# A change to a kernel

A Trainium2 kernel in Tile for eight cores. Each change is traced through the code before it is run; then its result is given, and at the end why.

## The inputs

From the reference program:

~~~python
D_MODEL = 2048
BATCH = 1
SEQ = 256
DEPTH = 2
CHUNK = 64
N_MIXERS = 2
N_HGRN_LAYERS = (DEPTH + 1) // 2
N_GMLP_LAYERS = DEPTH // 2
HGRN_EXPAND = 128
HGRN_HEADS = D_MODEL // HGRN_EXPAND
FORGET_DIM = HGRN_HEADS * HGRN_EXPAND
HGRN_HEAD_V = D_MODEL // HGRN_HEADS
HGRN_IN_WIDTH = 2 * FORGET_DIM + 2 * D_MODEL
GMLP_BLOCK = 128
GMLP_HALF = D_MODEL
GMLP_GROUPS = 16
GMLP_GROUP_DIM = GMLP_HALF // GMLP_GROUPS
D_FF = 4 * D_MODEL
NORM_EPS = 1e-6
kernel_name = "hgrn2_gmlp_interleaved_trunk"
_drawn_inputs = setup_float32
def setup_float32(seed: int = 0) -> dict:
    key = jax.random.key(0)
    ks = jax.random.split(key, 16)
    f32 = jnp.float32
    nrm = lambda k, shape, scale: jax.random.normal(k, shape, f32) * scale
    return {
        "x": nrm(ks[0], (BATCH, SEQ, D_MODEL), 1.0),
        "norm_mix": 1.0 + nrm(ks[1], (DEPTH, D_MODEL), 0.05),
        "norm_mlp": 1.0 + nrm(ks[2], (DEPTH, D_MODEL), 0.05),
        "final_norm": 1.0 + nrm(ks[3], (D_MODEL,), 0.05),
        "hgrn_w_in": nrm(ks[4], (N_HGRN_LAYERS, D_MODEL, HGRN_IN_WIDTH), D_MODEL ** -0.5),
        "hgrn_w_out": nrm(ks[5], (N_HGRN_LAYERS, D_MODEL, D_MODEL), D_MODEL ** -0.5),
        "hgrn_g_norm": 1.0 + nrm(ks[6], (N_HGRN_LAYERS, HGRN_HEAD_V), 0.05),
        "hgrn_lb_logits": nrm(ks[7], (DEPTH + 1, FORGET_DIM), 0.5),
        "gmlp_w_in": nrm(ks[8], (N_GMLP_LAYERS, D_MODEL, 2 * GMLP_HALF), D_MODEL ** -0.5),
        "gmlp_w_out": nrm(ks[9], (N_GMLP_LAYERS, GMLP_HALF, D_MODEL), GMLP_HALF ** -0.5),
        "gmlp_ln_gain": 1.0 + nrm(ks[10], (N_GMLP_LAYERS, GMLP_HALF), 0.05),
        "gmlp_ln_bias": nrm(ks[11], (N_GMLP_LAYERS, GMLP_HALF), 0.02),
        "gmlp_w_spatial": nrm(ks[12], (N_GMLP_LAYERS, GMLP_GROUPS, GMLP_BLOCK, GMLP_BLOCK), GMLP_BLOCK ** -0.5),
        "gmlp_b_spatial": 1.0 + nrm(ks[13], (N_GMLP_LAYERS, GMLP_GROUPS, GMLP_BLOCK), 0.1),
        "mlp_w1": nrm(ks[14], (DEPTH, D_MODEL, D_FF), D_MODEL ** -0.5),
        "mlp_w2": nrm(ks[15], (DEPTH, D_FF, D_MODEL), D_FF ** -0.5),
    }
def setup_float32(seed=0):
    import zlib
    import numpy as np
    out = dict(_drawn_inputs(seed))
    spreads = {}
    factors = {'gmlp_ln_gain': 3.694, 'gmlp_ln_bias': 8.0}
    for name, (base, spread) in spreads.items():
        noise = np.random.default_rng([zlib.crc32(name.encode()), seed]).standard_normal(out[name].shape)
        drawn = base * np.exp(spread * noise) if base else spread * noise
        out[name] = __import__('jax').numpy.asarray(drawn.astype(out[name].dtype))
    for name, factor in factors.items():
        out[name] = (out[name] * factor).astype(out[name].dtype)
    return out
def setup_inputs():
    return {k: jnp.asarray(v).astype(jnp.bfloat16) for k, v in setup_float32(0).items()}
~~~

## The kernel

This version passes the check below. Parts that the changes do not touch are left out, as marked.

~~~python
from concourse import mybir, masks
import concourse.bass as bass
import heapq
ACT = mybir.ActivationFunctionType
OP = mybir.AluOpType
F32 = mybir.dt.float32
BF16 = mybir.dt.bfloat16
I32 = mybir.dt.int32
AX = mybir.AxisListType
EPS = 1e-6
C8 = ("core_a", "core_b", "hbm")
def input_shard_spec():
# ... lines 13 to 25 left out
def kernel(tc, ins, outs):
# ... lines 27 to 29 left out
    V, S, P, T = nc.vector, nc.scalar, nc.gpsimd, nc.tensor
    DEP = mybir.DependencyInfo(mybir.DependencyClass.Sync, mybir.DependencyReason.DATA)
    wq = []
    st = {"sem": 0, "sm": 0, "pace": 4, "hold": False, "w": 0}
    pend = []
    def pump(n=1, gate=None):
        for _ in range(min(n, len(pend))):
            _, out_ap, in_ap, small = pend.pop(0)
            d = nc.sync.dma_start(out=out_ap, in_=in_ap)
            if small:
                continue
            if len(wq) >= st["pace"]:
                tc.add_manual_dep(d.ins, wq[-st["pace"]].ins.name, DEP, reason="pace")
            if gate is not None:
                tc.add_manual_dep(d.ins, gate.ins.name, DEP, reason="gate")
                gate = None
            wq.append(d)
    def need(key):
        while any(e[0] == key for e in pend):
            pump()
    def wdma(out_ap, in_ap, key=None, small=False):
        pend.append((key, out_ap, in_ap, small))
    mmul = T.matmul
    with (
        tc.sbuf_pool(name="wp", bufs=1) as wp,
        tc.sbuf_pool(name="act", bufs=1) as ap,
        tc.psum_pool(name="ps", bufs=1) as pp,
        tc.manual_schedule(),
    ):
        def mm():
            return pp.tile([128, 512], F32, name="mm", tag="mm", bufs=5)
        def sm():
            return pp.tile([128, 512], F32, name="sm", tag="sm", bufs=3)
        def smb():
            return pp.tile([128, 1024], BF16, name="smb", tag="sm", bufs=3)
        S.preload_act_table_set("natural_log_exp_and_others")
        rmx = ap.tile([18, 128], BF16, name="rmx")
# ... lines 67 to 74 stand in the diff
        R_MLP, R_LB, R_GN, R_LNG = 0, 4, 10, 11
        S.dma_start(out=rows[4:10, :], in_=ins["hgrn_lb_logits"][:, :].rearrange("l (m p) -> (l m) p", p=128))
        S.dma_start(out=rows[0:4, :], in_=ins["norm_mlp"][:, :].rearrange("l (m p) -> (l m) p", p=128))
        S.dma_start(out=rows[10:11, :], in_=ins["hgrn_g_norm"][:, :])
        S.dma_start(out=rows[11:13, :], in_=ins["gmlp_ln_gain"][:, :].rearrange("l (m p) -> (l m) p", p=128))
        w_in = wp.tile([128, 4, 16, 256], BF16, name="w_in", tag="W", bufs=3)
        def load_wo(src, name, ks=range(0, 16, 4), t=None):
            if t is None:
                t = wp.tile([128, 16, 256], BF16, name=name, tag="WO", bufs=2)
            for k in ks:
                wdma(t[:, k:k + 4, :], src[0, 128 * k:128 * (k + 4), :].rearrange("(k p) f -> p k f", p=128), name)
            return t
        def load_w1(l):
            t = wp.tile([128, 16, 1024], BF16, name=f"w1_{l}", tag="W", bufs=3)
            for c in range(0, 1024, 256):
                for k in range(0, 16, 4):
                    wdma(t[:, k:k + 4, c:c + 256],
                         ins["mlp_w1"][l, 128 * k:128 * (k + 4), c:c + 256].rearrange("(k p) f -> p k f", p=128), ("w1", l, c // 256))
            return t
        def load_w2(l):
            t = wp.tile([128, 8, 2048], BF16, name=f"w2_{l}", tag="W", bufs=3)
            for c in range(0, 2048, 256):
                for k in range(0, 8, 4):
                    wdma(t[:, k:k + 4, c:c + 256],
# ... lines 99 to 105 stand in the diff
                    wdma(xo[:, hf, :], ins["x"][0, 128 * hf:128 * hf + 128, bass.ds(pid * 256, 256)], small=True)
            for k in range(0, 16, 4):
                wdma(w_in[:, qi, k:k + 4, :],
                     ins["hgrn_w_in"][0, 128 * k:128 * (k + 4), bass.ds(pid * 256 + 2048 * qo, 256)].rearrange("(k p) f -> p k f", p=128))
        pump(99)
# ... lines 111 to 115 left out
        lnb = ap.tile([128, 256], BF16, name="lnb")
        wdma(lnb[:], ins["gmlp_ln_bias"][0:1, :].broadcast_to([128, 256]), small=True)
        grow = ap.tile([128, 256], BF16, name="grow")
# ... lines 119 to 125 stand in the diff
        onesb = ap.tile([128, 512], BF16, name="onesb")
        V.memset(onesb[:], 1.0)
        onesf = ap.tile([128, 128], F32, name="onesf")
        V.memset(onesf[:], 1.0)
        epst = ap.tile([128, 1], F32, name="epst")
        V.memset(epst[:], EPS)
# ... lines 132 to 135 left out
        identf = ap.tile([128, 128], F32, name="identf")
        V.tensor_copy(out=identf[:], in_=identb[:])
        def halves(t):
            return [t[:, 2048 * hf:2048 * hf + 2048].rearrange("p (r f) -> p r f", r=8) for hf in range(2)]
        xs_t = [ap.tile([128, 4096], BF16, name=f"xs{i}") for i in range(3)]
        xs = [halves(t) for t in xs_t]
        xT = xs_t[1][:].rearrange("p (k t) -> p k t", k=16)
        xsm = [ap.tile([128, 8, 2], F32, name=f"xsm{i}") for i in range(11)]
        shared = [t[:] for t in xs_t] + [t[:] for t in xsm]
        with tc.collective(replica_groups=[list(range(8))], shared_outs=shared, sems=40) as cc:
            def ag(dst, src, **how):
                s = cc.sems[st["sem"]]
                st["sem"] += 1
                inc = cc.remote_dma_broadcast_einops(dst, src, remote_sem=s, **(how or {"repeat": "R p f -> S p R f"}))
                cc.wait_inc(s, inc, acquire=[dst])
# ... lines 151 to 161 left out
            def bc_row(col, dst, eng=None):
                dg = ap.tile([128, 128], F32, name="dg", tag="dg", bufs=2)
                V.tensor_scalar(out=dg[:], in0=identf[:], scalar1=col, scalar2=None, op0=OP.mult)
                p_ = sm()
# ... lines 166 to 170 left out
            hp = hp_cm.__enter__()
            Et = [hp.tile([128, 2, 8, 128], BF16, name=f"Et{hf}") for hf in range(2)]
            for hf in range(2):
                V.memset(Et[hf][:], 0.0)
            def warm_up(n):
                warm = sm() if st["w"] else mm()
                for _ in range(n):
                    T.matmul(warm[:, 0:512], lhsT=onesb[:, 0:128], rhs=onesb[:], start=True, stop=True)
            warm_up(4)
            prx = smb()
            T.transpose(prx[:, 0:16], rmx[0:16, :], identb[0:16, 0:16])
            pmx = ap.tile([128, 16], F32, name="pmx")
            V.tensor_copy(out=pmx[:], in_=prx[:, 0:16])
            pmx1 = ap.tile([128, 2], F32, name="pmx1")
            def g_mix(l, m):
                return pmx1[:, m:m + 1]
# ... lines 187 to 216 stand in the diff
            lbe = ap.tile([128, 3, 2], F32, name="lbe")
            lbs = ap.tile([128, 2], F32, name="lbs")
# ... lines 219 to 237 stand in the diff
                V.tensor_tensor(out=lbm[:], in0=lbm[:], in1=lg[2], op=OP.max)
                for j in range(3):
                    P.tensor_tensor(out=lbe[:, j, :], in0=lg[j], in1=lbm[:], op=OP.subtract)
                S.activation(out=lbe[:], in_=lbe[:], func=ACT.Exp)
                P.tensor_tensor(out=lbs[:], in0=lbe[:, 0, :], in1=lbe[:, 1, :], op=OP.add)
                P.tensor_tensor(out=lbs[:], in0=lbs[:], in1=lbe[:, 2, :], op=OP.add)
# ... lines 244 to 249 stand in the diff
                px = smb()
                for m in range(2):
                    for hf in range(2):
                        T.transpose(px[:, 256 * m + 128 * hf:256 * m + 128 * hf + 128], xo[:, hf, 128 * m:128 * m + 128], identb[:])
                S.activation(out=h0[:].rearrange("p m t -> p (m t)"), in_=px[:, 0:512], func=ACT.Copy)
# ... lines 255 to 286 stand in the diff
                (P if hf else V).tensor_tensor(out=bp[:, :, SL[hf]], in0=b[:, :, SL[hf]], in1=u[:, :, SL[hf]], op=OP.add)
            def decay(hf, i2):
                t0 = 128 * hf
                n = 32 * (i2 + 1)
                D = hp.tile([128, 2, 2, 128], F32, name="D", tag="D", bufs=2)
                r = b[:, :, t0 + 32 * i2 + 7:t0 + 32 * i2 + 24:16].unsqueeze(3).to_broadcast([128, 2, 2, n])
# ... lines 293 to 303 stand in the diff
                sl = SL[hf]
                (P if hf else V).tensor_tensor(out=A1[:, :, sl], in0=b[:, :, sl], in1=Lq[:, :, sl], op=OP.subtract)
            def q_arg2(hf):
                sl = SL[hf]
                V.tensor_tensor(out=A2[:, :, sl].rearrange("p h (i j) -> p h i j", j=16), in0=A1[:, :, sl].rearrange("p h (i j) -> p h i j", j=16),
                                in1=b[:, :, 128 * hf + 7:128 * hf + 128:16].unsqueeze(3).to_broadcast([128, 2, 8, 16]), op=OP.subtract)
            def q_exp(hf):
                S.activation(out=A2[:, :, SL[hf]], in_=A2[:, :, SL[hf]], func=ACT.Exp)
            def q_tilde(hf):
# ... lines 313 to 323 stand in the diff
                psc = sm()
                for h in range(2):
                    for i in range(8):
                        T.matmul(psc[:, 128 * h + 16 * i:128 * h + 16 * i + 16], lhsT=Et[hf][:, h, i, :],
                                 rhs=qt[:, h, 128 * hf + 16 * i:128 * hf + 16 * i + 16], start=True, stop=True)
                V.copy_predicated(out=sct[hf][:].rearrange("p h t -> p (h t)"), mask=cmask[:].rearrange("p h t -> p (h t)").bitcast(I32), data=psc[:, 0:256])
# ... lines 330 to 435 stand in the diff
            class Task:
                def __init__(self, gen, at):
                    self.gen, self.done, self.val = gen, False, None
# ... lines 439 to 449 left out
            def spend(us):
                clk["t"] += us
                run_due()
# ... lines 453 to 459 left out
            def kslice(t, kt):
                return t[:, kt // 2, 128 * (kt % 2):128 * (kt % 2) + 128]
            def sumsq(h, sl):
# ... lines 463 to 465 left out
                p_ = sm()
# ... lines 467 to 475 left out
            def rsqrt_col(ss):
                r = ms_eps(ss)
                q = ap.tile([128, 1], F32, name="rsq", tag="rsq", bufs=8)
                P.tensor_tensor(out=q[:], in0=r[:], in1=mhalf[:], op=OP.pow)
                return q
            def out_proj_pe(W, src):
                need("w_out" if W is w_out else "wgo")
                pw = [mm(), mm()]
                for m in range(2):
                    for kt in range(16):
                        mmul(pw[m][:, 0:128], lhsT=W[:, kt, 128 * m:128 * m + 128], rhs=kslice(src, kt), start=(kt == 0), stop=(kt == 15))
                    spend(1.05)
                return pw
            def out_proj_post(pw, hold, holdg, gain, hf, hnew, dst, after):
                sl = SL[hf]
# ... lines 491 to 498 stand in the diff
                yield 2.0
                t = yield from sumsq(hnew, sl)
                yield 6.0
# ... lines 502 to 505 left out
            def s2_row(r, hf):
                s2 = ap.tile([128, 128], F32, name="s2", tag="s2", bufs=2)
                dg = ap.tile([128, 128], F32, name="dg", tag="dg", bufs=2)
                V.tensor_scalar(out=dg[:], in0=identf[:], scalar1=r[:], scalar2=None, op0=OP.mult)
                for m in range(2):
                    P.tensor_scalar(out=h1g[:, m, SL[hf]], in0=h1[:, m, SL[hf]], scalar1=g_mix(1, m), scalar2=None, op0=OP.mult)
                yield 1.5
                p_ = sm()
                T.matmul(p_[:, 0:128], lhsT=onesf[:], rhs=dg[:], start=True, stop=True)
                S.activation(out=s2[:], in_=p_[:, 0:128], func=ACT.Copy)
                return s2
            def mlp_up(W, src):
                aT = ap2.tile([128, 8, 128], BF16, name="aT", tag="aT", bufs=2)
                def evac(f, n, p_):
# ... lines 520 to 537 stand in the diff
                for c in range(8):
                    need(("w2", 0, c))
                ptf = pt[:].rearrange("p s f -> p (s f)")
                groups = [((0,), (1,))] + [((2, 3),)] + [(tuple(range(c, c + 4)),) for c in (4, 8)] + [((12, 13),), ((14, 15),)]
                for gi in part:
                    banks = [(cts, mm()) for cts in groups[gi]]
                    n = 0
                    if len(banks) == 2:
                        for k in range(8):
                            for cts, p_ in banks:
                                mmul(p_[:, 0:128], lhsT=W[:, k, 128 * cts[0]:128 * cts[0] + 128], rhs=aT[:, k, :], start=(k == 0), stop=(k == 7))
                        spend(1.05)
                    else:
                        cts, p_ = banks[0]
                        for j, ct in enumerate(cts):
                            for k in range(8):
                                mmul(p_[:, 128 * j:128 * j + 128], lhsT=W[:, k, 128 * ct:128 * ct + 128], rhs=aT[:, k, :], start=(k == 0), stop=(k == 7))
                            if j % 2 == 1:
                                spend(1.05)
                    for bi, (cts, p_) in enumerate(banks):
                        w = 128 * len(cts)
                        o = ptf[:, 128 * cts[0]:128 * cts[0] + w]
                        if (gi + bi) % 2 == 0:
                            S.activation(out=o, in_=p_[:, 0:w], func=ACT.Copy)
                        else:
                            V.tensor_copy(out=o, in_=p_[:, 0:w])
            def new_ptk():
                return ap2.tile([128, 8, 128], BF16, name="ptk", tag="ptk", bufs=2)
            def fin_down(aT, pt, part, s0, n, eng):
                W = w2[1][:].rearrange("p k (s m f) -> p k s m f", s=8, m=2)
                for c in range(s0, s0 + n):
                    need(("w2", 1, c))
                p_ = mm()
# ... lines 571 to 580 left out
            def rs_sum(rs, s2, on_pe):
                sm_ = ap2.tile([128, 2, 128], F32, name="rsum", tag="rsum", bufs=1)
                s2b = s2[:].unsqueeze(1).to_broadcast([128, 2, 128])
                if on_pe:
                    p_ = sm()
# ... lines 586 to 592 left out
            h1 = ap.tile([128, 2, 256], F32, name="h1", tag="h", bufs=3)
            h1g = ap.tile([128, 2, 256], F32, name="h1g", tag="hgp3", bufs=1)
            tk1 = []
            for hf in range(2):
                pw = out_proj_pe(w_out, xs[0][hf])
                tk1.append(spawn(out_proj_post(pw, h0, h0g, lambda m: g_mlp(0, m), hf, h1, xs[2][hf], s2_row)))
# ... lines 599 to 603 left out
            for qi, qo in enumerate((1, 0)):
                for k in range(0, 16, 4):
                    wdma(wg[:, qi, k:k + 4, :],
                         ins["gmlp_w_in"][0, 128 * k:128 * (k + 4), bass.ds(pid * 256 + 2048 * qo, 256)].rearrange("(k p) f -> p k f", p=128), ("wg", qi))
# ... lines 608 to 615 stand in the diff
                sl = SL[hf]
                a2a(xs[1][hf], pt[:])
                yield 3.4
                s2 = join(tk1[hf])
                sm_ = rs_sum(xs[1][hf], s2, hf == 0)
                yield 1.5 if hf == 0 else 2.6
                hg = ap.tile([128, 256], BF16, name="hg", tag="hg", bufs=4)
                for m in range(2):
                    V.scalar_tensor_tensor(out=hg[:, 128 * m:128 * m + 128], in0=sm_[:, m, :], scalar=g_mix(1, m), in1=h1g[:, m, sl], op0=OP.mult, op1=OP.add)
                ag(xs[0][hf], hg[:])
                V.tensor_tensor(out=h2[:, :, sl], in0=sm_[:], in1=h1[:, :, sl], op=OP.add)
                yield 0.5
                t = yield from sumsq(h2, sl)
                for m in range(2):
                    P.tensor_scalar(out=h2g[:, m, sl], in0=h2[:, m, sl], scalar1=g_mlp(1, m), scalar2=None, op0=OP.mult)
                yield 3.0
                return rsqrt_col(small_recv(t, 1)[:])
            def new_pt():
                return ap2.tile([128, 8, 256], BF16, name="pt", tag="pt", bufs=1)
# ... lines 635 to 649 left out
            def gmlp_in(hf, rc):
                src = xs[0][hf]
# ... lines 652 to 671 left out
            def gmlp_mix(hf, rc, pv, pu, u_ready):
# ... lines 673 to 679 left out
                dg = ap.tile([128, 128], F32, name="dg", tag="dg", bufs=2)
                V.tensor_scalar(out=dg[:], in0=identf[:], scalar1=rc[:], scalar2=None, op0=OP.mult)
                yield 0.6
                p_ = sm()
# ... lines 684 to 716 left out
            def tok_major(r, hf):
                p_ = sm()
# ... lines 719 to 753 left out
            def store(hf, t):
                sr = ap.tile([128, 1], F32, name="fss", tag="fss", bufs=2)
                V.tensor_reduce(out=sr[:], in_=t.rearrange("p r n -> p (r n)"), axis=AX.X, op=OP.add)
# ... lines 757 to 759 left out
                for r0 in (0, 4):
                    for p in range(2):
                        src = dpart(1, hf, p)[:, r0:r0 + 4, :]
                        if (r0, p) == (4, 0):
                            S.activation(out=ot[:, r0:r0 + 4, p, :], in_=src, func=ACT.Copy, scale=rc[:])
                        else:
# ... lines 766 to 787 stand in the diff
            fin_down(aA, p1, 1, 0, 4, V)
            join(kgB)
            gout(1)
            fin_down(aA, p0, 0, 4, 4, S)
            k1 = spawn(post1(0, p0, 0, ssf[0]))
            run_due()
# ... lines 794 to 800 stand in the diff
            fin_down(aB, p0, 0, 0, 4, S)
            fin_down(aB, p0, 0, 4, 4, V)
            k1 = spawn(post1(1, p0, 0, ssf[1]))
            run_due()
            fin_down(aB, p1, 1, 0, 4, S)
            fin_down(aB, p1, 1, 4, 2, S)
            fin_down(aB, p1, 1, 6, 2, V)
# ... lines 808 to 812 left out
~~~

## The check

Each version is built for the chip and then run in the instruction-level simulator with its race detector on. The run must end, and the outputs must be finite and agree with the reference within bounds. A version can fail by a data race, a semaphore race, a deadlock, NaN or inf, wrong values, a read of memory that it has not written, or a refusal by the build. The simulator fills memory that was never written with NaN and refuses most reads of bytes that still belong to an earlier tile. Tile gives a tile its slot at its first write; tiles of one tag take their slots in the order in which the code first writes them, while other ready work may be reordered; a deadlock over slots is found when the kernel is built. The race detector takes semaphore waits and drains, with what follows from them, as order. Queue order serves between TensorE's matmuls and transposes, except in the row-tile case below; on another engine it does not order a compute instruction's write after an earlier compute instruction's read, whatever the distance. It also counts as data races, when nothing orders them, two engines on one PSUM bank and 32-partition quadrant, reads included; two matmuls from different row tiles of one tiling mode into one bank and quadrant; and two Pool instructions in which different Q7 cores both read or both write the same 16 partitions, the cores being counted from each operand's start partition. A wait on an engine's compute instruction covers its earlier compute instructions. Most reads of SBUF or PSUM bytes last written under another tensor's name are refused, padding included.

## Change 1, to the kernel above

~~~diff
--- before.py
+++ after.py
@@ -67,8 +67,8 @@
         S.dma_start(out=rmx[0:16, :], in_=ins["norm_mix"][0, :].rearrange("(k p) -> k p", p=128))
         xf_t = wp.tile([128, 16384], BF16, name="xf", tag="W", bufs=3)
         xf = xf_t[:, 0:4096].rearrange("p (c h f) -> p c h f", c=2, h=2)
-        for ch in range(2):
-            for hf in range(2):
+        for hf in range(2):
+            for ch in range(2):
                 wdma(xf[:, ch, hf, :], ins["x"][0, 128 * hf:128 * hf + 128, 1024 * ch:1024 * ch + 1024])
         pump(99)
         rows = ap.tile([32, 128], BF16, name="rows")
@@ -99,7 +99,7 @@
                          ins["mlp_w2"][l, 128 * k:128 * (k + 4), c:c + 256].rearrange("(k p) f -> p k f", p=128), ("w2", l, c // 256))
             return t
         xo = ap.tile([128, 2, 256], BF16, name="xo")
-        for qi, qo in enumerate((1, 0, 3, 2)):
+        for qi, qo in enumerate((1, 0, 2, 3)):
             if qi == 2:
                 wdma(rmx[16:18, :], ins["norm_mix"][1, bass.ds(pid * 256, 256)].rearrange("(k p) -> k p", p=128), small=True)
                 for hf in range(2):
@@ -119,7 +119,7 @@
         wdma(grow[:], ins["final_norm"][:].rearrange("(o f) -> o f", o=1).broadcast_to([128, 256]), small=True)
         w1 = [load_w1(0), None]
         w2 = [load_w2(0), None]
-        pump(4 + 4 + 8)
+        pump(999)
         identb = ap.tile([128, 128], BF16, name="identb")
         masks.make_identity(nc, identb[:])
         hp_cm = tc.sbuf_pool(name="hg", bufs=1)
@@ -187,30 +187,6 @@
             ssp = ap.tile([128, 2, 2], F32, name="ssp")
             par = ap.tile([128, 13], F32, name="par")
             pr = sm()
-            for n, (ch, hf) in enumerate(((0, 0), (0, 1), (1, 0), (1, 1))):
-                px = smb()
-                for k in range(8):
-                    T.transpose(px[:, 128 * k:128 * k + 128], xf[:, ch, hf, 128 * k:128 * k + 128], identb[:])
-                dst = xT[:, 8 * ch:8 * ch + 8, 128 * hf:128 * hf + 128]
-                pxv = px[:].rearrange("p (k t) -> p k t", k=8)
-                warm_up(1)
-                gx = pmx[:, 8 * ch:8 * ch + 8].unsqueeze(2).to_broadcast([128, 8, 128])
-                V.tensor_tensor(out=dst, in0=pxv, in1=gx, op=OP.mult)
-                junk = ap.tile([128, 1024], BF16, name="junk", tag="junk", bufs=1)
-                S.activation(out=junk[:], in_=xf[:, ch, hf, :], func=ACT.Square, accum_out=ssp[:, hf, ch:ch + 1])
-                if n == 2:
-                    T.matmul(pr[:, 0:13], lhsT=rows[0:13, :], rhs=identb[0:13, 0:13], start=True, stop=True)
-                    S.activation(out=par[:], in_=pr[:, 0:13], func=ACT.Copy)
-            os_ = [ap.tile([128, 256], BF16, name=f"os{hf}") for hf in range(2)]
-            sct = [hp.tile([128, 2, 128], BF16, name=f"sct{hf}") for hf in range(2)]
-            for hf in range(2):
-                P.memset(sct[hf][:], 0.0)
-            cmask = ap.tile([128, 2, 128], F32, name="cmask")
-            P.memset(cmask[:], 1.0)
-            P.affine_select(out=cmask[:], in_=cmask[:], compare_op=OP.is_ge, fill=0.0, base=0,
-                            pattern=[[0, 2], [1, 128]], channel_multiplier=-1)
-            h0 = ap.tile([128, 2, 256], F32, name="h0", tag="h", bufs=3)
-            h0g = ap.tile([128, 2, 256], F32, name="h0g", tag="hgp", bufs=1)
             rc0 = ap.tile([128, 2], F32, name="rc0")
             rsb0 = ap.tile([128, 256], F32, name="rsb0")
             lbm = ap.tile([128, 2], F32, name="lbm")
@@ -219,19 +195,21 @@
             lb = ap.tile([128, 2], F32, name="lb")
             oml = ap.tile([128, 2], F32, name="oml")
             SL = [slice(0, 128), slice(128, 256)]
-            def rs0_chain():
-                P.tensor_tensor(out=rc0[:], in0=ssp[:, :, 0], in1=ssp[:, :, 1], op=OP.add)
-                S.activation(out=rc0[:], in_=rc0[:], func=ACT.Ln, bias=epst[:], scale=1.0 / 2048)
-                S.activation(out=rc0[:], in_=rc0[:], func=ACT.Exp, scale=-0.5)
+            def rc_chain(hf):
+                P.tensor_tensor(out=rc0[:, hf:hf + 1], in0=ssp[:, hf, 0:1], in1=ssp[:, hf, 1:2], op=OP.add)
+                S.activation(out=rc0[:, hf:hf + 1], in_=rc0[:, hf:hf + 1], func=ACT.Ln, bias=epst[:], scale=1.0 / 2048)
+                S.activation(out=rc0[:, hf:hf + 1], in_=rc0[:, hf:hf + 1], func=ACT.Exp, scale=-0.5)
+            def rc_diag(hf):
+                dg = ap.tile([128, 128], F32, name="dg", tag="dg", bufs=2)
+                V.tensor_scalar(out=dg[:], in0=identf[:], scalar1=rc0[:, hf:hf + 1], scalar2=None, op0=OP.mult)
+                return dg
+            def rc_row(hf, dg):
                 p_ = sm()
-                dgs = []
-                for hf in range(2):
-                    dg = ap.tile([128, 128], F32, name="dg", tag="dg", bufs=2)
-                    V.tensor_scalar(out=dg[:], in0=identf[:], scalar1=rc0[:, hf:hf + 1], scalar2=None, op0=OP.mult)
-                    dgs.append(dg)
-                for hf in range(2):
-                    T.matmul(p_[:, SL[hf]], lhsT=onesf[:], rhs=dgs[hf][:], start=True, stop=True)
-                V.tensor_copy(out=rsb0[:], in_=p_[:, 0:256])
+                T.matmul(p_[:, 0:128], lhsT=onesf[:], rhs=dg[:], start=True, stop=True)
+                if hf == 0:
+                    S.activation(out=rsb0[:, SL[hf]], in_=p_[:, 0:128], func=ACT.Copy)
+                else:
+                    V.tensor_copy(out=rsb0[:, SL[hf]], in_=p_[:, 0:128])
             def params():
                 lg = [par[:, R_LB + 2 * j:R_LB + 2 * j + 2] for j in range(3)]
                 V.tensor_tensor(out=lbm[:], in0=lg[0], in1=lg[1], op=OP.max)
@@ -244,6 +222,36 @@
                 P.tensor_tensor(out=lbs[:], in0=lbs[:], in1=mone[:].to_broadcast([128, 2]), op=OP.pow)
                 P.tensor_tensor(out=lb[:], in0=lbe[:, 0, :], in1=lbs[:], op=OP.mult)
                 P.tensor_scalar(out=oml[:], in0=lb[:], scalar1=-1.0, scalar2=1.0, op0=OP.mult, op1=OP.add)
+            dgs = [None, None]
+            for n, (ch, hf) in enumerate(((0, 0), (1, 0), (0, 1), (1, 1))):
+                px = smb()
+                for k in range(8):
+                    T.transpose(px[:, 128 * k:128 * k + 128], xf[:, ch, hf, 128 * k:128 * k + 128], identb[:])
+                dst = xT[:, 8 * ch:8 * ch + 8, 128 * hf:128 * hf + 128]
+                pxv = px[:].rearrange("p (k t) -> p k t", k=8)
+                warm_up(1)
+                gx = pmx[:, 8 * ch:8 * ch + 8].unsqueeze(2).to_broadcast([128, 8, 128])
+                V.tensor_tensor(out=dst, in0=pxv, in1=gx, op=OP.mult)
+                junk = ap.tile([128, 1024], BF16, name="junk", tag="junk", bufs=1)
+                S.activation(out=junk[:], in_=xf[:, ch, hf, :], func=ACT.Square, accum_out=ssp[:, hf, ch:ch + 1])
+                if n == 1:
+                    rc_chain(0)
+                if n == 2:
+                    T.matmul(pr[:, 0:13], lhsT=rows[0:13, :], rhs=identb[0:13, 0:13], start=True, stop=True)
+                    S.activation(out=par[:], in_=pr[:, 0:13], func=ACT.Copy)
+                    params()
+                    dgs[0] = rc_diag(0)
+            rc_chain(1)
+            os_ = [ap.tile([128, 256], BF16, name=f"os{hf}") for hf in range(2)]
+            sct = [hp.tile([128, 2, 128], BF16, name=f"sct{hf}") for hf in range(2)]
+            for hf in range(2):
+                P.memset(sct[hf][:], 0.0)
+            cmask = ap.tile([128, 2, 128], F32, name="cmask")
+            P.memset(cmask[:], 1.0)
+            P.affine_select(out=cmask[:], in_=cmask[:], compare_op=OP.is_ge, fill=0.0, base=0,
+                            pattern=[[0, 2], [1, 128]], channel_multiplier=-1)
+            h0 = ap.tile([128, 2, 256], F32, name="h0", tag="h", bufs=3)
+            h0g = ap.tile([128, 2, 256], F32, name="h0g", tag="hgp", bufs=1)
             def g_mlp(l, m):
                 return par[:, R_MLP + 2 * l + m:R_MLP + 2 * l + m + 1]
             def own_columns():
@@ -255,32 +263,52 @@
                 pr = sm()
                 T.matmul(pr[:, 0:2], lhsT=rmx[0:18, :], rhs=identb[0:18, 16:18], start=True, stop=True)
                 S.activation(out=pmx1[:], in_=pr[:, 0:2], func=ACT.Copy)
+            def own_gain():
                 for m in range(2):
                     P.tensor_scalar(out=h0g[:, m, :], in0=h0[:, m, :], scalar1=g_mlp(0, m), scalar2=None, op0=OP.mult)
             def ht(name, dt=F32):
-                tag = {"A1": "fs", "A2": "e1", "gs": "M1"}.get(name, name)
-                return hp.tile([128, 2, 256], dt, name=name, tag=tag, bufs=1)
-            def mms(ps, q_, kts, nh, hf=None, h0_=0):
+                return hp.tile([128, 2, 256], dt, name=name, tag=name, bufs=1)
+            def proj(ps, q_, kts, hf, heads):
                 for kt in kts:
-                    for h in range(h0_, h0_ + nh):
-                        rhs = xT[:, kt, :] if hf is None else xT[:, kt, SL[hf]]
-                        o = ps[h][:, 0:256] if hf is None else ps[0][:, 128 * h:128 * h + 128]
-                        mmul(o, lhsT=w_in[:, q_, kt, 128 * h:128 * h + 128], rhs=rhs, start=(kt == 0), stop=(kt == 15))
+                    for h in heads:
+                        o = ps[h][:, 0:128] if len(ps) == 2 else ps[0][:, 128 * h:128 * h + 128]
+                        mmul(o, lhsT=w_in[:, q_, kt, 128 * h:128 * h + 128], rhs=xT[:, kt, SL[hf]], start=(kt == 0), stop=(kt == 15))
+            def evac(dst, ps, hf):
+                sl = SL[hf]
+                if len(ps) == 2:
+                    for h in range(2):
+                        V.tensor_tensor(out=dst[:, h, sl], in0=ps[h][:, 0:128], in1=rsb0[:, sl], op=OP.mult)
+                else:
+                    V.tensor_tensor(out=dst[:, :, sl], in0=ps[0][:, 0:256].rearrange("p (h t) -> p h t", h=2),
+                                    in1=rsb0[:, sl].unsqueeze(1).to_broadcast([128, 2, 128]), op=OP.mult)
             def mmi(ps, kts, hf):
                 for kt in kts:
-                    mmul(ps[:, 0:256], lhsT=xT[:, kt, SL[hf]], rhs=w_in[:, 3, kt, :], start=(kt == 0), stop=(kt == 15))
+                    mmul(ps[:, 0:256], lhsT=xT[:, kt, SL[hf]], rhs=w_in[:, 2, kt, :], start=(kt == 0), stop=(kt == 15))
             fs, e1, L1, M1, b, u = [ht(n) for n in ("fs", "e1", "L1", "M1", "b", "u")]
             bp = u
-            qs, qc, A1, A2 = [ht(n) for n in ("qs", "qc", "A1", "A2")]
+            qs, qc = [ht(n) for n in ("qs", "qc")]
+            A1, A2, gs = fs, e1, M1
             Lq = qc
             qt = ht("qt", BF16)
-            gs, gc = [ht(n) for n in ("gs", "gc")]
+            gc = ht("gc")
             Lg = gc
             vt = hp.tile([128, 2, 256], BF16, name="vt")
             kd = hp.tile([128, 2, 128], BF16, name="kd")
             kdt = hp.tile([128, 2, 128], BF16, name="kdt")
             SA = hp.tile([128, 2, 128], BF16, name="SA")
             qi_ = hp.tile([128, 2, 128], BF16, name="qi_")
+            def f_evac(hf):
+                sl = SL[hf]
+                evac(fs, pf[hf], hf)
+                V.tensor_scalar(out=fs[:, :, sl], in0=fs[:, :, sl], scalar1=-9.9, scalar2=None, op0=OP.max)
+            def f_logs(hf):
+                sl = SL[hf]
+                S.activation(out=e1[:, :, sl], in_=fs[:, :, sl], func=ACT.Exp, scale=-1.0)
+                S.activation(out=L1[:, :, sl], in_=e1[:, :, sl], func=ACT.Ln, bias=1.0)
+                P.tensor_tensor(out=u[:, :, sl], in0=fs[:, :, sl], in1=L1[:, :, sl], op=OP.add)
+            def f_logs2(hf):
+                for h in range(2):
+                    S.activation(out=M1[:, h, SL[hf]], in_=e1[:, h, SL[hf]], func=ACT.Ln, bias=1.0, scale=lb[:, h:h + 1])
             def scans(hf):
                 for h in range(2):
                     V.tensor_tensor_scan(out=b[:, h, SL[hf]], data0=M1[:, h, SL[hf]], data1=L1[:, h, SL[hf]], initial=0.0, op0=OP.add, op1=OP.subtract)
@@ -293,11 +321,12 @@
                 q_ = bp[:, :, t0:t0 + n].unsqueeze(2).to_broadcast([128, 2, 2, n])
                 V.tensor_tensor(out=D[:, :, :, 0:n], in0=r, in1=q_, op=OP.subtract)
                 return lambda: S.activation(out=Et[hf][:, :, 2 * i2:2 * i2 + 2, 0:n], in_=D[:, :, :, 0:n], func=ACT.Exp)
-            def q_silu(hf):
-                sl = SL[hf]
-                for h in range(2):
-                    V.tensor_tensor(out=qs[:, h, sl], in0=pq[h][:, sl], in1=rsb0[:, sl], op=OP.mult)
+            def q_evac(hf):
+                sl = SL[hf]
+                evac(qs, pq[hf], hf)
                 V.tensor_scalar(out=qc[:, :, sl], in0=qs[:, :, sl], scalar1=-40.0, scalar2=None, op0=OP.max)
+            def q_logs(hf):
+                sl = SL[hf]
                 S.activation(out=qc[:, :, sl], in_=qc[:, :, sl], func=ACT.Exp, scale=-1.0)
                 S.activation(out=Lq[:, :, sl], in_=qc[:, :, sl], func=ACT.Ln, bias=1.0)
             def q_arg1(hf):
@@ -313,11 +342,12 @@
                 sl = SL[hf]
                 for h in range(2):
                     V.scalar_tensor_tensor(out=qt[:, h, sl], in0=qs[:, h, sl], scalar=oml[:, h:h + 1], in1=A2[:, h, sl], op0=OP.mult, op1=OP.mult)
-            def gate(hf, pg):
-                sl = SL[hf]
-                V.tensor_tensor(out=gs[:, :, sl], in0=pg[:, 0:256].rearrange("p (h t) -> p h t", h=2),
-                                in1=rsb0[:, sl].unsqueeze(1).to_broadcast([128, 2, 128]), op=OP.mult)
+            def g_evac(hf):
+                sl = SL[hf]
+                evac(gs, pg[hf], hf)
                 V.tensor_scalar(out=gc[:, :, sl], in0=gs[:, :, sl], scalar1=-40.0, scalar2=None, op0=OP.max)
+            def g_logs(hf):
+                sl = SL[hf]
                 S.activation(out=gc[:, :, sl], in_=gc[:, :, sl], func=ACT.Exp, scale=-1.0)
                 S.activation(out=Lg[:, :, sl], in_=gc[:, :, sl], func=ACT.Ln, bias=1.0)
             def scores(hf):
@@ -330,106 +360,125 @@
             def vout(hf, pv):
                 S.activation(out=vt[:, hf, :], in_=pv[:, 0:256], func=ACT.Copy, scale=rc0[:, hf:hf + 1])
             def attend(hf):
-                po = mm()
+                po = sm()
                 for h in range(2):
                     T.matmul(po[:, 128 * h:128 * h + 128], lhsT=vt[:, hf, 128 * h:128 * h + 128], rhs=sct[hf][:, h, :], start=True, stop=(hf == 0))
                     if hf == 1:
                         T.matmul(po[:, 128 * h:128 * h + 128], lhsT=SA[:, h, :], rhs=qi_[:, h, :], start=False, stop=True)
                 sq = hp.tile([128, 256], BF16, name="sq", tag="sq", bufs=2)
                 S.activation(out=sq[:], in_=po[:, 0:256], func=ACT.Square)
-                t1 = hp.tile([128, 2, 128], F32, name="t1", tag="t1", bufs=1)
-                V.scalar_tensor_tensor(out=t1[:], in0=po[:, 0:256].rearrange("p (h t) -> p h t", h=2), scalar=par[:, R_GN:R_GN + 1], in1=gs[:, :, SL[hf]], op0=OP.mult, op1=OP.mult)
-                return sq, t1
-            def onorm(hf, sq, t1, act=(None, None), dve=(None, None)):
-                run = lambda f: f() if f else None
+                return po, sq
+            def norm_log(sq):
                 pb = sm()
                 T.matmul(pb[:, 0:256], lhsT=onesb[:, 0:128], rhs=sq[:], start=True, stop=True)
                 Lo = hp.tile([128, 2, 128], F32, name="Lo", tag="Lo", bufs=1)
                 S.activation(out=Lo[:].rearrange("p h t -> p (h t)"), in_=pb[:, 0:256], func=ACT.Ln, bias=epst[:], scale=1.0 / 128)
-                run(dve[0])
-                run(act[0])
+                return Lo
+            def gated(hf, po):
+                t1 = hp.tile([128, 2, 128], F32, name="t1", tag="t1", bufs=1)
+                V.scalar_tensor_tensor(out=t1[:], in0=po[:, 0:256].rearrange("p (h t) -> p h t", h=2), scalar=par[:, R_GN:R_GN + 1], in1=gs[:, :, SL[hf]], op0=OP.mult, op1=OP.mult)
+                return t1
+            def norm_exp(hf, Lo):
                 V.scalar_tensor_tensor(out=Lo[:], in0=Lo[:], scalar=0.5, in1=Lg[:, :, SL[hf]], op0=OP.mult, op1=OP.add)
                 S.activation(out=Lo[:], in_=Lo[:], func=ACT.Exp, scale=-1.0)
-                run(dve[1])
-                o = V.tensor_tensor(out=os_[hf][:].rearrange("p (h t) -> p h t", h=2), in0=t1[:], in1=Lo[:], op=OP.mult)
+            def o_out(hf, t1, Lo):
+                V.tensor_tensor(out=os_[hf][:].rearrange("p (h t) -> p h t", h=2), in0=t1[:], in1=Lo[:], op=OP.mult)
                 ag(xs[0][hf], os_[hf][:])
-                if hf == 0:
-                    pump(6, o)
             st["w"] = 1
-            pf = [mm(), mm()]
-            mms(pf, 0, range(0, 13), 2)
-            rs0_chain()
-            mms(pf, 0, range(13, 16), 2)
-            params()
-            pq = [mm(), mm()]
-            mms(pq, 1, range(0, 8), 2)
+            A, B = 0, 1
+            K16 = range(16)
+            pf, pq, pg = [None, None], [None, None], [None, None]
+            pf[A] = [mm(), mm()]
+            proj(pf[A], 0, range(12), A, (0, 1))
+            rc_row(A, dgs[0])
+            proj(pf[A], 0, range(12, 16), A, (0, 1))
+            f_evac(A)
+            f_logs(A)
+            f_logs2(A)
+            dgs[1] = rc_diag(B)
+            pf[B] = [mm()]
+            proj(pf[B], 0, K16, B, (0,))
+            rc_row(B, dgs[1])
+            proj(pf[B], 0, K16, B, (1,))
+            scans(A)
+            pq[A] = [mm(), mm()]
+            proj(pq[A], 1, K16, A, (0, 1))
+            f_evac(B)
+            q_evac(A)
+            q_logs(A)
+            ex = [decay(A, 0), decay(A, 1)]
+            f_logs(B)
+            q_arg1(A)
+            q_arg2(A)
+            for e in ex:
+                e()
+            q_exp(A)
+            ex = [decay(A, 2), decay(A, 3)]
+            ex[0]()
+            f_logs2(B)
+            ex[1]()
+            q_tilde(A)
+            scans(B)
+            pq[B] = [mm()]
+            proj(pq[B], 1, K16, B, (0,))
+            own_columns()
+            piA = mm()
+            mmi(piA, K16, A)
+            vout(A, piA)
+            scores(A)
+            proj(pq[B], 1, K16, B, (1,))
+            poA, sqA = attend(A)
+            q_evac(B)
+            exB = [decay(B, 0), decay(B, 1)]
+            exB[0]()
+            pg[A] = [mm(), mm()]
+            proj(pg[A], 3, range(12), A, (0, 1))
+            LoA = norm_log(sqA)
+            proj(pg[A], 3, range(12, 16), A, (0, 1))
+            q_logs(B)
+            q_arg1(B)
+            own_gain()
             for h in range(2):
-                V.tensor_tensor(out=fs[:, h, :], in0=pf[h][:, 0:256], in1=rsb0[:], op=OP.mult)
-            V.tensor_scalar(out=fs[:], in0=fs[:], scalar1=-9.9, scalar2=None, op0=OP.max)
-            S.activation(out=e1[:], in_=fs[:], func=ACT.Exp, scale=-1.0)
-            S.activation(out=L1[:], in_=e1[:], func=ACT.Ln, bias=1.0)
-            for h in range(2):
-                S.activation(out=M1[:, h, :], in_=e1[:, h, :], func=ACT.Ln, bias=1.0, scale=lb[:, h:h + 1])
-            for hf in range(2):
-                P.tensor_tensor(out=u[:, :, SL[hf]], in0=fs[:, :, SL[hf]], in1=L1[:, :, SL[hf]], op=OP.add)
-            mms(pq, 1, range(8, 16), 2)
-            own_columns()
-            scans(0)
-            scans(1)
-            q_silu(0)
-            for i2 in range(4):
-                decay(0, i2)()
-            q_arg1(0)
-            q_arg2(0)
-            q_exp(0)
-            pgA = mm()
-            mms([pgA], 2, range(16), 1, 0, 0)
-            mms([pgA], 2, range(16), 1, 0, 1)
-            gate(0, pgA)
-            piA = mm()
-            mmi(piA, range(16), 0)
-            q_tilde(0)
-            vout(0, piA)
-            q_silu(1)
-            scores(0)
-            pgB = mm()
-            mms([pgB], 2, range(12), 1, 1, 0)
-            q_arg1(1)
-            decay(1, 0)()
-            ex = [decay(1, 1)]
-            sqA = attend(0)
-            def kd_exp(h):
                 S.activation(out=kd[:, h, :], in_=bp[:, h, 0:128], func=ACT.Exp, scale=-1.0, bias=b[:, h, 127:128])
-            kd_exp(0)
-            mms([pgB], 2, range(12, 16), 1, 1, 0)
-            mms([pgB], 2, range(0, 4), 1, 1, 1)
-            onorm(0, *sqA, act=(lambda: ex[0](), None), dve=(lambda: q_arg2(1), lambda: ex.append(decay(1, 2))))
-            kd_exp(1)
-            q_exp(1)
-            ex[1]()
-            S.activation(out=A1[:, :, SL[1]], in_=A1[:, :, SL[1]], func=ACT.Exp)
-            mms([pgB], 2, range(4, 16), 1, 1, 1)
-            decay(1, 3)()
-            q_tilde(1)
-            gate(1, pgB)
+            g_evac(A)
+            g_logs(A)
+            t1A = gated(A, poA)
+            exB[1]()
+            norm_exp(A, LoA)
+            exB.append(decay(B, 2))
+            o_out(A, t1A, LoA)
+            exB[2]()
+            q_arg2(B)
+            q_exp(B)
+            decay(B, 3)()
+            S.activation(out=A1[:, :, SL[B]], in_=A1[:, :, SL[B]], func=ACT.Exp)
+            q_tilde(B)
             piB = mm()
-            mmi(piB, range(0, 8), 1)
+            mmi(piB, range(0, 8), B)
             pk = smb()
             for h in range(2):
                 T.transpose(pk[:, 128 * h:128 * h + 128], kd[:, h, :], identb[:])
             V.tensor_copy(out=kdt[:].rearrange("p h s -> p (h s)"), in_=pk[:, 0:256])
-            V.tensor_tensor(out=qi_[:], in0=qs[:, :, SL[1]], in1=A1[:, :, SL[1]], op=OP.mult)
-            mmi(piB, range(8, 16), 1)
-            vout(1, piB)
-            scores(1)
+            V.tensor_tensor(out=qi_[:], in0=qs[:, :, SL[B]], in1=A1[:, :, SL[B]], op=OP.mult)
+            mmi(piB, range(8, 16), B)
+            vout(B, piB)
+            pg[B] = [mm()]
+            proj(pg[B], 3, K16, B, (0,))
+            scores(B)
             pS = sm()
             for h in range(2):
                 T.matmul(pS[:, 128 * h:128 * h + 128], lhsT=kdt[:, h, :], rhs=vt[:, 0, 128 * h:128 * h + 128], start=True, stop=True)
             for h in range(2):
                 V.tensor_scalar(out=SA[:, h, :], in0=pS[:, 128 * h:128 * h + 128], scalar1=oml[:, h:h + 1], scalar2=None, op0=OP.mult)
-            warm_up(5)
-            sqB = attend(1)
-            onorm(1, *sqB)
+            proj(pg[B], 3, range(8), B, (1,))
+            poB, sqB = attend(B)
+            proj(pg[B], 3, range(8, 16), B, (1,))
+            LoB = norm_log(sqB)
+            g_evac(B)
+            g_logs(B)
+            t1B = gated(B, poB)
+            norm_exp(B, LoB)
+            o_out(B, t1B, LoB)
             S.preload_act_table_set("gelu_and_others")
             clk = {"t": 0.0, "n": 0}
             heap = []
@@ -491,8 +540,6 @@
                 hg = ap.tile([128, 256], BF16, name="hg", tag="hg", bufs=4)
                 for m in range(2):
                     o = V.scalar_tensor_tensor(out=hg[:, 128 * m:128 * m + 128], in0=pw[m][:, 0:128], scalar=gain(m), in1=holdg[:, m, sl], op0=OP.mult, op1=OP.add)
-                if hnew is h1:
-                    pump(2 if hf == 0 else 99, o)
                 ag(dst, hg[:])
                 for m in range(2):
                     V.tensor_tensor(out=hnew[:, m, sl], in0=pw[m][:, 0:128], in1=hold[:, m, sl], op=OP.add)
@@ -520,18 +567,24 @@
                     r = ap2.tile([128, 256], F32, name="rl", tag="rl", bufs=2)
                     S.activation(out=r[:, 0:128 * n], in_=p_[:, 0:128 * n], func=ACT.Relu)
                     V.tensor_tensor(out=aT[:, f:f + n, :].rearrange("p a t -> p (a t)"), in0=r[:, 0:128 * n], in1=r[:, 0:128 * n], op=OP.mult)
-                for f in range(8):
-                    if f % 2 == 0 or f == 7:
-                        p_ = mm()
-                    need(("w1", 0 if W is w1[0] else 1, f // 2))
-                    o = 128 * (f % 2) if f < 6 else 0
-                    for kt in range(16):
-                        mmul(p_[:, o:o + 128], lhsT=W[:, kt, 128 * f:128 * f + 128], rhs=kslice(src, kt), start=(kt == 0), stop=(kt == 15))
-                    if f >= 6:
-                        evac(f, 1, p_)
-                    elif f % 2 == 1:
-                        evac(f - 1, 2, p_)
-                    spend(1.05)
+                def quarter(c):
+                    need(("w1", 0 if W is w1[0] else 1, c))
+                    for f in (2 * c, 2 * c + 1):
+                        if f % 2 == 0 or f == 7:
+                            p_ = mm()
+                        o = 128 * (f % 2) if f < 6 else 0
+                        for kt in range(16):
+                            mmul(p_[:, o:o + 128], lhsT=W[:, kt, 128 * f:128 * f + 128], rhs=kslice(src, kt), start=(kt == 0), stop=(kt == 15))
+                        if f >= 6:
+                            evac(f, 1, p_)
+                        elif f % 2 == 1:
+                            evac(f - 1, 2, p_)
+                        spend(1.05)
+                return aT, quarter
+            def mlp_up_all(W, src):
+                aT, q = mlp_up(W, src)
+                for c in range(4):
+                    q(c)
                 return aT
             def mlp_down(aT, pt, part):
                 W = w2[0]
@@ -608,8 +661,7 @@
             wgo = load_wo(ins["gmlp_w_out"], "wgo")
             w1[1] = load_w1(1)
             w2[1] = load_w2(1)
-            if not st["hold"]:
-                pump(999)
+            pump(999)
             h2 = ap.tile([128, 2, 256], F32, name="h2", tag="h", bufs=3)
             h2g = ap.tile([128, 2, 256], F32, name="h2g", tag="hgp", bufs=1)
             def post0(hf, pt):
@@ -766,22 +818,32 @@
                             V.tensor_scalar(out=ot[:, r0:r0 + 4, p, :], in0=src, scalar1=rc[:], scalar2=None, op0=OP.mult)
                     (S if r0 else nc.sync).dma_start(out=out[0, 128 * hf:128 * hf + 128, 256 * r0:256 * r0 + 1024], in_=ot[:, r0:r0 + 4, :, :].rearrange("p r m f -> p (r m f)"))
             ssf = [ap.tile([128, 2], F32, name=f"ssf{hf}") for hf in range(2)]
-            aA = mlp_up(w1[0], xs[2][0])
+            aA, qA = mlp_up(w1[0], xs[2][0])
+            qA(0)
+            qA(1)
+            aB, qB = mlp_up(w1[0], xs[2][1])
+            qB(0)
+            qA(2)
+            qB(1)
+            qA(3)
             spawn(gparams())
             pA = new_pt()
-            mlp_down(aA, pA, range(6))
+            mlp_down(aA, pA, range(3))
+            qB(2)
+            mlp_down(aA, pA, range(3, 6))
             k0A = spawn(post0(0, pA))
             run_due()
-            aB = mlp_up(w1[0], xs[2][1])
+            qB(3)
+            pB = new_pt()
+            mlp_down(aB, pB, range(3))
             kgA = gmlp_in(0, join(k0A))
-            pB = new_pt()
-            mlp_down(aB, pB, range(4))
+            mlp_down(aB, pB, (3,))
             join(kgA)
             gout(0)
             mlp_down(aB, pB, (4, 5))
             k0B = spawn(post0(1, pB))
             run_due()
-            aA = mlp_up(w1[1], xs[2][0])
+            aA = mlp_up_all(w1[1], xs[2][0])
             kgB = gmlp_in(1, join(k0B))
             p0, p1 = new_ptk(), new_ptk()
             fin_down(aA, p0, 0, 0, 4, S)
@@ -794,7 +856,7 @@
             fin_down(aA, p1, 1, 4, 4, V)
             k2 = spawn(post1(0, p1, 1, ssf[0]))
             run_due()
-            aB = mlp_up(w1[1], xs[2][1])
+            aB = mlp_up_all(w1[1], xs[2][1])
             join(k1)
             kS = spawn(store(0, join(k2)))
             p0, p1 = new_ptk(), new_ptk()
~~~

### Trace

1. Hunks in order.
 - xf loads: the two loops swap; same four slices of `xf`.
 - w_in: order (1, 0, 2, 3) in place of (1, 0, 3, 2).
 - `pump(999)` in place of `pump(4 + 4 + 8)`: all of w1_0 and w2_0 is queued early (tag W, bufs=3).
 - The transpose loop moves below `params`, ordered (0,0), (1,0), (0,1), (1,1); `rs0_chain` splits into `rc_chain`, `rc_diag`, `rc_row` (tags dg, sm).
 - `own_gain` splits off; `mms` becomes `proj` and `evac`; A1, A2, gs become names of fs, e1, M1.
 - The mixer is reissued by halves; `attend` takes its bank from sm instead of mm.
 - `pump` calls leave `onorm` and `out_proj_post`; the later `pump(999)` loses its `hold` test.
 - `mlp_up` returns `(aT, quarter)`; the A and B quarters interleave, and `pB` (tag pt, bufs=1) is written before `gmlp_in(0)`.

2. w_in indices. `for qi, qo in enumerate((1, 0, 2, 3))` puts column block 2 in w_in[2] and block 3 in w_in[3]. Previously the gate read index 2 holding block 3, and `mmi` read index 3 holding block 2. Now `proj(pg[A], 3, ...)` reads block 3 and `mmi` has `w_in[:, 2, kt, :]`, block 2. The `qi == 2` loads of rmx[16:18] and xo are still made. Consistent.

3. Does the early `pump(999)` deadlock over tag W? First writes run xf, w_in, w1_0, w2_0; with three slots w2_0 waits for xf, whose transposes and Square reads are traced later. The sync queue then stands at w2_0's first DMA. The xf readers need the xf loads, rmx[0:16] (ScalarE queue), identb and pmx. rmx[16:18], lnb and grow entered `pend` before w2 and leave first. So no printed reader of xf needs a transfer behind w2_0. The pace dependency points only to earlier DMAs. The second `pump(999)` has this shape in both versions, as `hold` starts False: it queues w2_1 before the readers of w1_0 are traced. Whether `tc.collective` puts a wait on the sync queue at entry is not in the printed lines; none is visible, so this stays a small residue.

4. Transpose loop and parameters. n=0 is (ch 0, hf 0), n=1 is (1, 0); after n=1 both `ssp[:, 0, 0:1]` and `ssp[:, 0, 1:2]` are written, and `rc_chain(0)` reads exactly those. After n=3 both values for hf 1 exist, and `rc_chain(1)` follows. At n=2 `pr` is filled and copied to `par`, then `params()` reads par; lbm, lbe, lbs, lb and oml are created above it. GpSimd gets only SBUF operands there. Is `pr` stuck for a slot? Its first write comes after px of n=2; the earlier px are freed by the V multiply of their own trip. Closed.

5. `rc_row` writes `rsb0[:, 0:128]` on ScalarE, later `rsb0[:, 128:256]` on VectorE. `f_evac(A)` follows `rc_row(A)`, and `f_evac(B)` follows `rc_row(B)`. dg has two slots, and dgs[0] and dgs[1] are the only two live. No unwritten read.

6. Accumulation groups. With two banks, `proj` interleaves heads 0 and 1 in separate banks. With one bank, pf[B] runs kt 0..15 of head 0 in columns 0:128, and only then head 1 in 128:256. The Trainium skill's PSUM page says a first matmul clears the bits of the whole bank but not the data; head 0 is finished by then, so its sums survive. pq[B] and pg[B] go the same way: pg[B] head 1 breaks at kt 8 for `attend(B)`, which uses another bank. piB breaks at kt 8 likewise, with its own bank. `evac` comes after both heads, each time with one PSUM input.

7. mm slots, five. pf[A] 2, pf[B] 1, pq[A] 2 make five. The sixth, pq[B], needs pf[A], read by `f_evac(A)` already issued. piA takes pf[A]'s other bank. pg[A] needs pf[B] (`f_evac(B)`) and pq[A] (`q_evac(A)`), both issued before. piB takes pq[A]'s second bank, and pg[B] a bank freed by `vout(A)` or `q_evac(B)`, both issued before. No wait points forward.

8. sm slots, three. poA is held from `attend(A)` to `gated(A, poA)`; between them only the `pb` of `norm_log` is written. For B: psc, pS, poB, pb, where psc and pS are freed by the V reads issued before poB and pb need slots. pk is read by V at once. Closed.

9. Aliases by half. A1=fs: `q_arg1(A)` writes fs[A] after `f_logs(A)` read it. A2=e1: `q_arg2(A)` writes e1[A] after `f_logs2(A)`; `f_logs2(B)` reads only e1[B]. gs=M1: `g_evac(A)` comes after `scans(A)`, `g_evac(B)` after `scans(B)`. These are one tile now, so no read crosses tile names, and Tile carries the write-after-read waits.

10. D slots, two. decay(A,0) and (A,1), their Exps, then (A,2) and (A,3); `ex[1]()` precedes decay(B,0). decay(B,2) comes after `exB[0]()`, and decay(B,3) after `exB[1]()`. Et[A] holds four pairs before `scores(A)`, and Et[B] four before `scores(B)`. A1[B] is exponentiated only after `q_arg2(B)` read it; qi_ then reads the result. kd, kdt and SA are each written before use; sct is cleared by `P.memset` before `copy_predicated`.

11. `own_columns` now runs between the heads of pq[B]; `own_gain` follows it, after par, and fills h0g before `out_proj_post` reads it. `pmx1` is written before `g_mix` is used. Closed.

12. Shared memory. xT is xs_t[1], which peers overwrite with `a2a(xs[1][hf], ...)`. A peer reaches that only after its `mlp_up` has this core's xs[2][0], sent after out_proj of A. That follows every `proj` and `mmi` on TensorE, whose matmuls, by the skill's TensorE page, complete in program order. The remote overwrite stays behind the reads.

13. MLP quarters. In `quarter(c)` f = 2c is even, so `p_` is always assigned; c=3 takes a second bank at f=7. Trips: c=0 evacuates f 0 and 1 together; c=3 evacuates 6 and 7 singly. The local `evac` takes (f, n, p_) and hides the outer one only there. `qB(0)` reads xs[2][1]: is its gather issued? The post task for hf 1 has no yield before `ag(dst, hg[:])`, and qA(0), qA(1) call `spend(1.05)` four times, each running due tasks. The start time in `spawn` is left out, but nothing printed delays it. Peers' rewrite of xs[2][1] waits on this core's B a2a, after qB(3).

14. aT has two slots: aA and aB. The third, for w1[1], comes after `mlp_down(aA, pA, range(3, 6))`. pt has one: pB's first write follows `spawn(post0(0, pA))`, `run_due()` and qB(3), so the a2a that reads pA, the first act of `post0`, is issued and the slot can come free. Parts 0..2, 3, 4..5 of pB are covered once each, all before `post0(1, pB)`. `gmlp_in` needs nothing from pB. w1_1 waits for qB(3), which does not need w1_1.

15. Weighing: no certain fault. Residues are the left-out entry of the collective against the early w2_0 DMA, and the left-out `spawn` timing. The riskiest new access is w2_0's write into xf's slot. It is closed by tag W's slot release, with no xf reader depending on later sync work. The forecast is a pass.

Verdict before the run: it passes the check (chance of passing: 77 in 100).

### Result

The version passed the check.

## Why change 1 passed

A near version deadlocked:

~~~text
concourse.bass_interp.DeadlockException: Deadlock detected!
Tile A2_346 (needed by I-490, InstTensorTensor from kernel.py::337) is waiting for a slot of tag 'e1' of pool 'hg' (bufs=1); all of that tag's slots are held by e1_338.
If the tiles on a line above must be live at the same time, raise bufs= for their tag or give some of them another tag.
Core 0, ins I-493, InstActivation from kernel.py::340 deadlocked waiting for instruction I-490, InstTensorTensor from kernel.py::337 to complete in instruction I-493
Core 0, ins I-495, InstTensorTensor from kernel.py::322 deadlocked waiting for instruction I-490, InstTensorTensor from kernel.py::337 to start in instruction I-495
[cut]
~~~

From that version to this one:

~~~diff
--- before.py
+++ after.py
@@ -268,6 +268,5 @@
                     P.tensor_scalar(out=h0g[:, m, :], in0=h0[:, m, :], scalar1=g_mlp(0, m), scalar2=None, op0=OP.mult)
             def ht(name, dt=F32):
-                tag = {"A1": "fs", "A2": "e1", "gs": "M1"}.get(name, name)
-                return hp.tile([128, 2, 256], dt, name=name, tag=tag, bufs=1)
+                return hp.tile([128, 2, 256], dt, name=name, tag=name, bufs=1)
             def proj(ps, q_, kts, hf, heads):
                 for kt in kts:
@@ -288,8 +287,9 @@
             fs, e1, L1, M1, b, u = [ht(n) for n in ("fs", "e1", "L1", "M1", "b", "u")]
             bp = u
-            qs, qc, A1, A2 = [ht(n) for n in ("qs", "qc", "A1", "A2")]
+            qs, qc = [ht(n) for n in ("qs", "qc")]
+            A1, A2, gs = fs, e1, M1
             Lq = qc
             qt = ht("qt", BF16)
-            gs, gc = [ht(n) for n in ("gs", "gc")]
+            gc = ht("gc")
             Lg = gc
             vt = hp.tile([128, 2, 256], BF16, name="vt")
~~~

The riskiest place is half A writing its A2 while half B still needs e1. The issue order is `f_logs(B)`, `q_arg1(A)`, `q_arg2(A)`, `q_exp(A)`, and only later `f_logs2(B)`, whose activations read `e1[:, h, SL[hf]]`. The line that keeps this right is `A1, A2, gs = fs, e1, M1`: A2 is the same tile, so `q_arg2(A)` overwrites only e1's half A, which `f_logs2(A)` has already read, and no new slot is asked for.

The near version gave A2 its own tile through `{"A1": "fs", "A2": "e1", "gs": "M1"}`, with bufs=1. The message names `A2_346` waiting for `e1_338`. I-490 needs the slot for A2, and A2 is first written by `q_arg2(A)`; I-493, an activation that waits for it, is `q_exp(A)`; I-495, a subtraction queued behind it, belongs to `decay(A, 2)` or `decay(A, 3)`. The slot is released only after every accessor of e1, including `f_logs2(B)`, which ScalarE reaches after `q_exp(A)`. That closes the cycle. The rule comes from the message and Tile's slot release.

The kernel before the change had the same tags but was protected by its order: the two M1 activations, which read e1 one head at a time over both halves, came before `q_arg2(0)`. In the near version fs and M1 had no such late reader: `f_logs(B)` precedes `q_arg1(A)`, and `scans(B)` precedes `g_evac(A)`. The build's deadlock gives no program, so nothing reaches a chip.

The trace in hindsight. Step 9 decided it: "These are one tile now, so no read crosses tile names", together with "`f_logs2(B)` reads only e1[B]". It closed the overwrite by halves and by the shared tile, but did not say that separate tiles on one tag would deadlock. Steps 3 and 14 rested on left-out lines: whose W slot w1_1 takes depends on the tag of wg, which is not printed, so "w1_1 waits for qB(3)" is a guess. Step 13 rested on the unseen body of `spawn`. Step 15 put the greatest risk at w2_0's write into xf's slot, but the first-write order of tag W gave w2_0 that slot before the change too, and only its DMAs were queued earlier; the near version failed at e1. The pass settles, for the build and the simulator, the doubts about the collective's entry against the early w2_0 load and about `spawn` timing.

To carry over. When a whole-tensor stage is split into halves that interleave, list for each bufs=1 tag the accessors of the old tile over both halves, and check that none of them depends on the first write of the next tile on that tag, or stands in an engine order fixed by `tc.manual_schedule()` behind that write or an instruction that waits for it. Where only disjoint halves are reused, writing through the same tile asks for no new slot.
